# Gated token mixing followed by a 32-expert, top-four mixture of experts

A Trainium2 kernel in Tile, and a series of changes to it. Each change is traced through the code, then its result is given.

After mixing and routing, the kernel walks up to 42 units: 32 experts and `NOV` = 10 overflow units. Each unit is a `tc.Switch` on its block count, where arm 0 means no rows and arms 1 to 5 mean 128 to 384 rows. In `run`, SP loads weight piece p of the 24 into one of twelve `raws` buffers, 15 pieces ahead; `splitw` on ScalarE and VectorE turns it into a high and a low part, 4 pieces ahead; TensorE multiplies, and `yout` scatters the result through GpSimd. `find` copies a unit's row indices and gates from `idxT` and `gateT`: columns 0 to 7 come from the first `combine`, columns 8 to 255 from the tables that `start` fetches into `tlr` and `others` combines. The framework derives the semaphore waits that order the tile accesses, and the code order inside an arm decides which access comes first.

## The inputs

The reference program's inputs, by name, type and shape:

~~~text
x: float32 [1, 1024, 1024]
c: float32 [1, 1024]
ctx: float32 [1, 256, 1024]
c_ctx: float32 [1024]
w_mod: float32 [1, 1024, 6144]
b_mod: float32 [1, 6144]
norm1: float32 [1, 1024]
w_in: float32 [1, 1024, 3584]
sgu_ln: float32 [1, 4, 128]
sgu_w: float32 [1, 4, 128, 128]
sgu_b: float32 [1, 4, 128]
lb_fwd: float32 [2, 512]
lb_bwd: float32 [2, 512]
hgrn_norm: float32 [1, 512]
w_out: float32 [1, 1024, 1024]
norm2: float32 [1, 1024]
router_w: float32 [1, 1024, 32]
router_b: float32 [1, 32]
w1: float32 [1, 32, 1024, 2048]
b1: float32 [1, 32, 2048]
w2: float32 [1, 32, 1024, 1024]
b2: float32 [1, 32, 1024]
final_norm: float32 [1024]
~~~

## The kernel

This version passes the check below. Parts that the changes do not touch are left out, as marked.

~~~python
import math
from contextlib import ExitStack
import concourse.bass as bass
import concourse.tile as tile
from concourse import mybir
from concourse._compat import with_exitstack
F32 = mybir.dt.float32
F32R = mybir.dt.float32r
BF = mybir.dt.bfloat16
F16 = mybir.dt.float16
I32 = mybir.dt.int32
U32 = mybir.dt.uint32
U8 = mybir.dt.uint8
AF = mybir.ActivationFunctionType
OP = mybir.AluOpType
AX = mybir.AxisListType
ET = mybir.EngineType
PSUM = bass.MemoryType.PSUM
DRAM = bass.MemoryType.DRAM
D = 1024
T = 1024
CT = 256
H = 4
NE = 32
FF = 1024
EPS = 1e-6
NB = 3
CAP = NB * 128
NOV = (4 * T - 1) // CAP
ARMS = [(0, [])] + [(128 * (k // 2) + 64 * (k % 2), [(b, 128) for b in range(k // 2)] + [(k // 2, 64)] * (k % 2))
                    for k in range(2, 2 * NB + 1)]
LA = 4
WB = LA + 2
RAWB = 12
PRE = 4
LD = LA + RAWB - 1
NP = 24
ORDER = [(0, j, h) for j in range(4) for h in range(4)] + [(1, d, h) for h in range(4) for d in range(2)]
GLU7 = 7.0 / (1.0 + math.exp(-7.0 * 1.702))
def bcast(src, n, parts=128, off=0):
    return bass.AP(tensor=src.tensor, offset=src.offset + off, ap=[[0, parts], [1, n]])
def mm3(nc, out, a, b, first, last):
    (ah, al), (bh, bl) = a, b
    nc.tensor.matmul(out, ah, bh, start=first, stop=False)
    nc.tensor.matmul(out, ah, bl, start=False, stop=False)
    nc.tensor.matmul(out, al, bh, start=False, stop=last)
@with_exitstack
def body(ctx, tc, A, out, stop=None, dbg=None):
    nc = tc.nc
    consts = ctx.enter_context(tc.tile_pool(name="consts", bufs=1))
    dram = ctx.enter_context(tc.tile_pool(name="dram", bufs=1, space=DRAM))
    xor = consts.tile([128, 128], I32, name="xor")
    iot = consts.tile([128, 128], I32, name="iot")
    iop = consts.tile([128, 128], I32, name="iop")
# ... lines 55 to 57 left out
    ident = consts.tile([128, 128], F32, name="ident")
    nc.vector.tensor_scalar(ident, xor, 0, None, op0=OP.is_equal)
    ones = consts.tile([128, 128], F32, name="ones")
    nc.vector.memset(ones, 1.0)
    epsc = consts.tile([128, 1], F32, name="epsc")
    nc.vector.memset(epsc, EPS)
    h2d = dram.tile([T + 128, D], F32, name="h2d")
    x2d = dram.tile([T, D], F32, name="x2d")
    accd = [dram.tile([T + 128, 512], F32, name=f"accd{d}") for d in range(2)]
    yd = dram.tile([8, 128, T], F32, name="yd")
    tabs = [dram.tile([128 * NE * 8, 2], F32, name=f"tab{k}") for k in range(4)]
    modd = dram.tile([4, D], F32, name="modd")
    def pool(stack, name, bufs=1, side=None):
        kw = {} if side is None else dict(side=side)
        return stack.enter_context(tc.tile_pool(name=name, bufs=bufs, reuse_waits="tile", **kw))
    def split(p, raw, name, bufs):
        hi = p.tile(list(raw.shape), F32R, name=name + "_hi", bufs=bufs)
        lo = p.tile(list(raw.shape), F32R, name=name + "_lo", bufs=bufs)
        nc.scalar.activation(hi, raw, AF.Copy)
        nc.vector.tensor_tensor(lo, raw, hi, op=OP.subtract)
        return hi, lo
    rt = pool(ctx, "rt", side="right")
    b1hl = rt.tile([64, 2048], F32R, name="b1hl")
    b2hl = rt.tile([64, 1024], F32R, name="b2hl")
    itp = pool(ctx, "itp", side="right")
    def wsrc(e, i):
        kind, j, h = ORDER[i]
        src, n = (A["w1"], 4) if kind == 0 else (A["w2"], 2)
        if isinstance(e, int):
            r = src[e * n + j]
        else:
            r = src[bass.ds(e * n + j, 1)].rearrange("o p c -> (o p) c")
        return r[:, h * 1024:h * 1024 + 1024]
    with ExitStack() as f:
# ... lines 92 to 97 left out
        ps = fi.enter_context(tc.tile_pool(name="ps", bufs=1, space=PSUM))
        hpool = pool(fr, "hpool", side="right")
        S0 = itp.tile([128, 2, H * 128], F32, name="S0").rearrange("p d (h t) -> p d h t", h=H)
        it4 = [itp.tile([128, 2, 512], F32, name=f"itok{i}") for i in range(4)]
        itok = [it4[i // 2][:, i % 2] for i in range(8)]
        cT = small.tile([128, 8, 2], F32, name="cT")
        nc.sync.dma_start(cT, A["cT"])
        cs = small.tile([128, 8, 2], F32, name="cs")
        nc.scalar.activation(cs, cT, AF.Sigmoid)
        nc.vector.tensor_tensor(cs, cs, cT, op=OP.mult)
        gs = small.tile([128, 16, 2], F32, name="gs")
        lbt = small.tile([128, 2, 2, H], F32, name="lbt")
        lb = small.tile([128, 2, H], F32, name="lb")
        lb1 = small.tile([128, 2, H], F32, name="lb1")
        nlb1 = small.tile([128, 2, H], F32, name="nlb1")
        nc.scalar.dma_start(lbt, A["lb"])
        bmc = small.tile([128, 48], F32, name="bmc")
        nc.scalar.dma_start(bmc, A["bmc"])
        n2c = small.tile([128, 8], F32, name="n2c")
        nc.scalar.dma_start(n2c, A["n2c"])
        n1c = small.tile([128, 8], F32, name="n1c")
        nc.scalar.dma_start(n1c, A["n1"])
        lcol = small.tile([128, 32], F32, name="lcol")
        def late_sum(g, j):
            acc = g["macc"][j % 2]
            for kc in range(8):
                wm = g["wml"][kc % 2]
                nc.sync.dma_start(wm, A["wm"][4 + j][:, kc * 512:kc * 512 + 512])
                if kc == 0:
                    nc.vector.tensor_scalar(acc, wm, cs[:, kc, 0:1], None, op0=OP.mult)
                else:
                    nc.vector.scalar_tensor_tensor(acc, wm, cs[:, kc, 0:1], acc, op0=OP.mult, op1=OP.add)
            return acc
        def late_col(j, acc):
            p = ps.tile([128, 512], F32, name="lv", bufs=2)
            for m in range(4):
                nc.tensor.matmul(p[:, m:m + 1], acc[:, m * 128:m * 128 + 128], ones[:, 0:1], start=True, stop=True)
            nc.vector.tensor_tensor(lcol[:, j * 4:j * 4 + 4], p[:, 0:4], bmc[:, 16 + j * 4:20 + j * 4], op=OP.add)
        def late_rows(p_):
            c = lcol[:, 16:24]
            nc.vector.scalar_tensor_tensor(c, c, 1.0, n2c, op0=OP.add, op1=OP.mult)
            p = ps.tile([128, 512], F32, name="lv", bufs=2)
            nc.tensor.transpose(p[0:32, 0:128], lcol, ident)
            rows = p_.tile([32, 128], F32, name="rows")
            nc.scalar.activation(rows, p[0:32, 0:128], AF.Copy)
            nc.scalar.dma_start(modd.rearrange("a (b c) -> (a b) c", c=128), rows)
        def slab(g, h):
            raw = slabs.tile([128, 8, 128], F32, name="raw", bufs=2)
            nc.sync.dma_start(raw, A["wi"][g * 4 + h])
            return split(slabs, raw, "sl", 2)
        def proj(w, h, n, ev):
            nn = min(n, 512)
            for i in range(n // nn):
                p = ps.tile([128, 512], F32, name="pj", bufs=3)
                for kc in range(8):
                    mm3(nc, p[:, :nn], (w[0][:, kc], w[1][:, kc]),
                        (h[0][:, kc, i * nn:i * nn + nn], h[1][:, kc, i * nn:i * nn + nn]), kc == 0, kc == 7)
                ev(slice(i * nn, i * nn + nn), p[:, :nn])
        def mixw(p_, g, between=None):
            hi = p_.tile([128, H, 8, 128], F32R, name="wt_hi", bufs=1)
            if between:
                between()
            lo = p_.tile([128, H, 8, 128], F32R, name="wt_lo", bufs=1)
            for h in range(H):
                raw = slabs.tile([128, 8, 128], F32, name="raw", bufs=2)
                nc.sync.dma_start(raw, A["wi"][g * 4 + h])
                nc.scalar.activation(hi[:, h], raw, AF.Copy)
                nc.vector.tensor_tensor(lo[:, h], raw, hi[:, h], op=OP.subtract)
            return hi, lo
        def projt(w, h, tt):
            p = ps.tile([128, H, 128], F32, name="pj", bufs=3)
            s = slice(tt * 128, tt * 128 + 128)
            for kc in range(8):
                mm3(nc, p, (h[0][:, kc, s], h[1][:, kc, s]), (w[0][:, :, kc], w[1][:, :, kc]), kc == 0, kc == 7)
            return p
        def flat(x):
            return x.rearrange("p c t -> p (c t)")
        fc = ExitStack()
        hcp = pool(fc, "hcp")
        with ExitStack() as f0:
            first = pool(f0, "first")
            cxT = first.tile([128, 8, CT], F32, name="cxT")
            nc.sync.dma_start(cxT, A["ctxT"])
            wmr = [first.tile([128, 1024], F32, name=f"wmr{i}") for i in range(4)]
            def wmod(j, k2):
                raw = wmr[k2]
                nc.sync.dma_start(raw, A["wm"][j][:, k2 * 1024:k2 * 1024 + 1024])
                return raw
            sqs = [first.tile([128, 512], F32, name=f"sq{i}") for i in range(2)]
            mrows = [first.tile([4, 512], F32, name=f"mrow{i}") for i in range(2)]
            rb = first.tile([128, CT + T], F32, name="rb")
            xTh = first.tile([128, 8, 512], F32, name="xTh")
# ... lines 190 to 195 left out
            px = ps.tile([128, 2, 512], F32, name="o")
            pc = ps.tile([128, 512], F32, name="pj", bufs=3)
# ... lines 198 to 216 left out
            cs4 = first.tile([128, 8, 4], F32R, name="cs4")
            nc.scalar.activation(cs4[:, :, 0:2], cs, AF.Copy)
            nc.vector.tensor_tensor(cs4[:, :, 2:4], cs, cs4[:, :, 0:2], op=OP.subtract)
            csz = first.tile([128, 8, 4], F32, name="csz")
            nc.vector.memset(csz[:, :, 2:4], 0.0)
            nc.vector.tensor_copy(csz[:, :, 0:2], cs)
            pg = ps.tile([128, 16, 4], F32, name="pm", bufs=1)
            for j in range(4):
                p = ps.tile([128, 512], F32, name="lv", bufs=2)
# ... lines 226 to 248 left out
            hc = [hcp.tile([128, 8, CT], F32R, name=n) for n in ("hc_hi", "hc_lo")]
            hx = [hpool.tile([128, 8, T], F32R, name=n) for n in ("hx_hi", "hx_lo")]
            ky = [hcp.tile([128, H, CT], F32, name=f"ky{d}") for d in range(2)]
            for i, (xt, n, who, _) in enumerate(parts):
                s = slice(0, n) if i < 2 else slice(512, 1024)
                hi, lo = hc if i == 0 else hx
                for kc in range(8):
                    if i and kc % 2:
                        nc.scalar.activation(xt[kc], xt[kc], AF.Identity, scale=gs[:, 8 + kc, who:who + 1],
                                             bias=gs[:, kc, who:who + 1])
# ... lines 259 to 268 left out
        with ExitStack() as f1:
            cp = pool(f1, "cp")
            wi = mixw(cp, 5)
            ictx = cp.tile([128, 2, 512], F32, name="ictx")
# ... lines 273 to 276 left out
            for d in range(2):
                fs = cp.tile([128, H, CT], F32, name="fs")
                ind = cp.tile([128, H, CT], BF, name="ind")
                dc = cp.tile([128, H, CT], F32, name="dc")
                end = slice(CT - 1, CT) if d == 0 else slice(0, 1)
                src = slice(1, CT) if d == 0 else slice(0, CT - 1)
                dst = slice(0, CT - 1) if d == 0 else slice(1, CT)
                nc.vector.memset(ind, 0.0)
                nc.vector.memset(ind[:, :, end], 1.0)
# ... lines 286 to 296 left out
            zr = cp.tile([128, D], F32, name="kt")
# ... lines 298 to 304 left out
            for src, c, dst in [(A["b1"], j, b1hl) for j in range(4)] + [(A["b2"], j, b2hl) for j in range(2)]:
                c = slice(c * 512, c * 512 + 512)
                bt = cp.tile([64, 512], F32, name="kt", bufs=1)
                nc.scalar.dma_start(bt[0:32], src[:, c])
# ... lines 309 to 311 left out
                bh = cp.tile([64, 512], F32R, name="bh", bufs=1)
# ... lines 313 to 315 left out
            for tt in range(2, 8):
                if tt in (4, 6):
                    d = tt // 2 - 2
                    kt = cp.tile([128, H, 2, 128], F32, name="kt", bufs=1)
                    for h2 in range(0, H, 2):
                        p = ps.tile([128, 2, 2, 128], F32, name="pm", bufs=1)
# ... lines 322 to 325 left out
                    p = ps.tile([128, H, 128], F32, name="pm", bufs=1)
# ... lines 327 to 333 left out
        with ExitStack() as f1:
            gp = pool(f1, "gp")
            g = {}
            def tiles():
                g["vt"] = gp.tile([128, 8, H, 128], F32, name="vt")
                g["u"] = [gp.tile([128, T], F32, name=f"u{i}") for i in range(H)]
                g["z"] = gp.tile([128, 4, 128], F32, name="z")
                g["wml"] = [gp.tile([128, 512], F32, name=f"wml{i}") for i in range(2)]
                g["macc"] = [gp.tile([128, 512], F32, name=f"macc{i}") for i in range(2)]
            def gate(h):
                u = g["u"][h]
                proj(slab(0, h), hx, T, lambda s, p: nc.scalar.activation(u[:, s], p, AF.Gelu_apprx_tanh))
# ... lines 346 to 351 left out
            swT = gp.tile([128, H, 128], F32, name="swT")
            nc.scalar.dma_start(swT, A["swT"])
            sb = gp.tile([128, H, 128], F32, name="sb")
            nc.scalar.dma_start(sb, bcast(A["sb"], 512))
            sln = gp.tile([128, H], F32, name="sln")
            nc.scalar.dma_start(sln, A["sln"])
            mv = gp.tile([128, 8, H, 2], F32, name="mv")
            accs = {0: late_sum(g, 0)}
            for tt in range(8):
# ... lines 361 to 365 left out
                st = gp.tile([128, H, 6], F32, name="bst", bufs=2)
# ... lines 367 to 369 left out
            rs = gp.tile([128, 8, H], F32, name="rs")
# ... lines 371 to 374 left out
            for h in range(H):
# ... lines 376 to 378 left out
                for t4 in range(0, 8, 4):
                    p = ps.tile([128, 4, 128], F32, name="lv", bufs=2)
# ... lines 381 to 392 left out
        LV = (1, 2, 4, 8, 16, 32, 64)
        with ExitStack() as f1:
            bp = pool(f1, "bp")
            hn = bp.tile([128, H], F32, name="hn")
            nc.scalar.dma_start(hn, A["hn"])
            mlv = bp.tile([128, 7, 128], U8, name="mlv")
            t0 = bp.tile([128, 128], I32, name="t0")
# ... lines 400 to 402 left out
            def projections(h):
                q = bp.tile([128, T], F32, name="q", bufs=2)
                ga = bp.tile([128, 2, T], F32, name="ga", bufs=2)
                proj(slab(2, h), hx, T, lambda s, p: nc.scalar.activation(q[:, s], p, AF.Copy))
                for d in range(2):
                    proj(slab(3 + d, h), hx, T, lambda s, p: nc.scalar.activation(ga[:, d, s], p, AF.Sigmoid))
                return q, ga
            def ch(x, c):
                return x[:, c * 128:c * 128 + 128]
            def core(h, q, ga):
                KB = bp.tile([128, 2, T], F32, name="KB")
                QA = bp.tile([128, 2, T], F32, name="QA")
                GC = bp.tile([128, 2, T], F32, name="GC")
                S = bp.tile([128, 8, 128], F32, name="S")
# ... lines 417 to 421 left out
                def scores(K, Q, i):
                    for c4 in range(0, 8, 4):
                        p = ps.tile([128, 4, 128], F32, name="lv", bufs=2)
                        for c in range(4):
                            nc.tensor.matmul(p[:, c], ch(K, c4 + c), ch(Q, c4 + c), start=True, stop=True)
                        if i is None:
                            nc.scalar.activation(S[:, c4:c4 + 4], p, AF.Copy)
                        else:
                            nc.vector.copy_predicated(S[:, c4:c4 + 4],
                                                      mlv[:, i].unsqueeze(1).to_broadcast([128, 4, 128]), p)
                K = bp.tile([128, T], F32, name="K", bufs=2)
# ... lines 433 to 436 left out
                for i, hf in enumerate(LV):
                    nb = T // (2 * hf)
                    def vw(x):
                        return x.rearrange("p (b two f) -> p b two f", two=2, f=hf)
                    K = bp.tile([128, T], F32, name="K", bufs=2)
                    Q = bp.tile([128, T], F32, name="Q", bufs=2)
# ... lines 443 to 454 left out
                sg = bp.tile([128, T], F32, name="sg")
                def evg(s, p):
                    nc.scalar.activation(sg[:, s], p, AF.Sigmoid)
                    nc.vector.tensor_tensor(sg[:, s], sg[:, s], p, op=OP.mult)
                proj(slab(6, h), hx, T, evg)
                st = ga.rearrange("p d (c t) -> p d c t", t=128)
                for d in range(2):
                    kt = bp.tile([128, 8, 128], F32, name="kt")
                    order = list(range(8)) if d == 0 else list(range(7, -1, -1))
                    nc.vector.tensor_copy(st[:, d, order[0]], S0[:, d, h])
                    for half in range(2):
                        cs4 = order[half * 4:half * 4 + 4]
                        p = ps.tile([128, 4, 128], F32, name="lv", bufs=2)
# ... lines 468 to 470 left out
                        p = ps.tile([128, 4, 128], F32, name="pm", bufs=1)
                        for n, c in enumerate(cs4):
                            if half == 1 and n == 3:
                                break
                            nc.tensor.matmul(p[:, n], kt[:, half * 4 + n], itok[c][:, h * 128:h * 128 + 128],
# ... lines 476 to 479 left out
                o = ps.tile([128, 8, 128], F32, name="o")
# ... lines 481 to 485 left out
                sq = bp.tile([128, T], F32, name="K", bufs=2)
                r = bp.tile([128, T], F32, name="Q", bufs=2)
                nc.scalar.activation(sq, of, AF.Square)
                for i in range(2):
                    s = slice(i * 512, i * 512 + 512)
                    p = ps.tile([128, 512], F32, name="lv", bufs=2)
                    nc.tensor.matmul(p, ones, sq[:, s], start=True, stop=True)
# ... lines 493 to 502 left out
            who = wop.tile([128, 8, D], F32R, name="wo_hi")
            wlo = wop.tile([128, 8, D], F32R, name="wo_lo")
            for kc in range(8):
                raw = slabs.tile([128, 8, 128], F32, name="raw", bufs=2)
# ... lines 507 to 509 left out
            def yload(tt):
                y = [slabs.tile([128, 8, 128], t, name=n, bufs=2) for t, n in ((F32, "raw"), (F32R, "sl_hi"), (F32R, "sl_lo"))]
                k = slice(0, 8 if tt > 1 else 7)
                nc.sync.dma_start(y[0][:, k], yd[k, :, tt * 128:tt * 128 + 128].rearrange("k p t -> p k t"))
                return y
            def ysplit(tt, y):
                yr, yh, yl = y
                k = slice(0, 8 if tt > 1 else 7)
                nc.scalar.activation(yh[:, k], yr[:, k], AF.Copy)
                nc.vector.tensor_tensor(yl[:, k], yr[:, k], yh[:, k], op=OP.subtract)
                if tt < 2:
                    y = r[:, tt * 128:tt * 128 + 128]
                    nc.scalar.activation(yh[:, 7], y, AF.Copy)
                    nc.vector.tensor_tensor(yl[:, 7], y, yh[:, 7], op=OP.subtract)
            def products(y, n, ks, pp):
                yr, yh, yl = y
                sn = slice(n * 512, n * 512 + 512)
                for kc in ks:
                    mm3(nc, pp[n], (yh[:, kc], yl[:, kc]), (who[:, kc, sn], wlo[:, kc, sn]), kc == 0, kc == 7)
            def banks(tt):
                return [ps.tile([128, 512], F32, name="lv" if tt % 2 else "pj", bufs=2 + (tt + 1) % 2) for n in range(2)]
# ... lines 531 to 536 left out
        idxT = rt.tile([128, NE * 8 + 8], I32, name="idxT")
        gateT = rt.tile([128, NE * 8 + 8], F32, name="gateT")
        iotf = rt.tile([128, 128], F32, name="iotf")
        nc.vector.tensor_copy(iotf, iot)
        iopf = rt.tile([128, 128], F32, name="iopf")
        nc.vector.tensor_copy(iopf, iop)
        pmod = rt.tile([64, 128], F32, name="pmod")
        nc.vector.tensor_copy(pmod[0:32], iopf[0:32])
        nc.vector.tensor_scalar(pmod[32:64], iopf[32:64], -32.0, None, op0=OP.add)
        nbi = rt.tile([1, NE + NOV], I32, name="nbi")
        rest = rt.tile([1, 1], I32, name="rest")
        ngi = rt.tile([1, NE + NOV], I32, name="ngi")
        eovi = rt.tile([1, NOV], I32, name="eovi")
        ebi = rt.tile([1, NOV], I32, name="ebi")
        eovf = rt.tile([64, NOV], F32, name="eovf")
        dum = rt.tile([128, 1], F32, name="dum")
# ... lines 553 to 555 left out
    with fi, fw:
        op = pool(fw, "op", 2)
        mods = op.tile([128, 3072], F32, name="mods", bufs=1)
        nc.scalar.dma_start(mods, bcast(modd, 3072))
        rw = op.tile([128, 8, NE], F32, name="rw", bufs=1)
        nc.scalar.dma_start(rw, A["rw"])
        rb = op.tile([128, NE], F32, name="rb2", bufs=1)
        nc.scalar.dma_start(rb, bcast(A["rb"], NE))
        selt = op.tile([128, 8, NE], BF, name="selt", bufs=1)
        oh = op.tile([128, 8, 4, NE], F32, name="oh", bufs=1)
        mx = op.tile([128, 8, 8], F32, name="mx", bufs=1)
        ix = op.tile([128, 8, 8], U32, name="ix", bufs=1)
        ixf = op.tile([128, 8, 4], F32, name="ixf", bufs=1)
        tri = op.tile([128, 128], BF, name="tri", bufs=1)
        nc.vector.tensor_tensor(tri, iopf, iotf, op=OP.is_lt)
        onesb = op.tile([128, 128], BF, name="onesb", bufs=1)
        nc.vector.memset(onesb, 1.0)
        tok1 = op.tile([128, 8], F32, name="tok1", bufs=1)
        nc.vector.tensor_scalar(tok1, iotf[:, 0:8], 128.0, 1.0, op0=OP.mult, op1=OP.add)
        nc.vector.tensor_tensor(tok1, tok1, iopf[:, 0:8], op=OP.add)
        e8 = op.tile([128, NE], F32, name="e8", bufs=1)
        nc.vector.tensor_scalar(e8, iotf[:, 0:NE], 8.0, float(NB), op0=OP.mult, op1=OP.add)
        ucol = op.tile([128, 3], F32, name="ucol", bufs=1)
        nc.vector.tensor_scalar(ucol[:, 1:2], iopf[:, 0:1], float(NB), None, op0=OP.mult)
        nc.vector.tensor_scalar(ucol[:, 2:3], iopf[:, 0:1], -float(CAP), -float(CAP), op0=OP.mult, op1=OP.add)
        tot = op.tile([128, 9, NE], F32, name="tot", bufs=1)
        nc.vector.memset(tot[:, 0], 0.0)
        x2s, h2s, hTs, lgs, xrs = {}, {}, {}, {}, {}
        def add(tt, n):
            if n == 0:
                x2s[tt] = op.tile([128, D], F32, name="x2")
            x2, sn = x2s[tt], slice(n * 512, n * 512 + 512)
            nc.vector.tensor_tensor(x2[:, sn], pps[tt][n], mods[:, sn], op=OP.mult)
            nc.vector.tensor_tensor(x2[:, sn], x2[:, sn], xrs[tt][:, sn], op=OP.add)
        def square(tt):
            s = slice(tt * 128, tt * 128 + 128)
            x2, xr = x2s[tt], xrs.pop(tt)
            nc.sync.dma_start(x2d[s], x2)
            ss = op.tile([128, 4], F32, name="ss")
            nc.scalar.activation(xr, x2, AF.Square, accum_out=ss[:, 0:1])
            nc.scalar.activation(ss[:, 1:2], ss[:, 0:1], AF.Sqrt, scale=1.0 / D, bias=epsc)
            return ss
        def norm(tt, ss):
            s = slice(tt * 128, tt * 128 + 128)
            x2 = x2s.pop(tt)
            nc.vector.reciprocal(ss[:, 2:3], ss[:, 1:2])
            h2 = h2s[tt] = op.tile([128, D], F32, name="h2")
            for n in range(2):
                sn = slice(n * 512, n * 512 + 512)
                nc.vector.scalar_tensor_tensor(h2[:, sn], x2[:, sn], ss[:, 2:3], mods[:, 2048 + n * 512:2560 + n * 512],
                                               op0=OP.mult, op1=OP.mult)
                nc.vector.tensor_tensor(h2[:, sn], h2[:, sn], mods[:, 1024 + n * 512:1536 + n * 512], op=OP.add)
            nc.sync.dma_start(h2d[s], h2)
        def turn(tt):
            hT = hTs[tt] = op.tile([128, 8, 128], F32, name="hT")
            h2 = h2s.pop(tt)
            for g in range(2):
                p = ps.tile([128, 4, 128], F32, name="pj", bufs=3) if g else ps.tile([128, 8, 128], F32, name="o")
                for i in range(4):
                    nc.tensor.transpose(p[:, i], h2[:, (g * 4 + i) * 128:(g * 4 + i) * 128 + 128], ident)
                nc.scalar.activation(hT[:, g * 4:g * 4 + 4], p[:, 0:4], AF.Copy)
        def score(tt):
            hT = hTs.pop(tt)
            p = ps.tile([128, 512], F32, name="pm", bufs=1)
            for kc in range(8):
                nc.tensor.matmul(p[0:NE, :128], rw[:, kc], hT[:, kc], start=kc == 0, stop=kc == 7)
            lgs[tt] = op.tile([NE, 128], F32, name="lgT")
            nc.scalar.activation(lgs[tt], p[0:NE, :128], AF.Copy)
        def choose(tt):
            p = ps.tile([128, 512], F32, name="pm", bufs=1)
            nc.tensor.transpose(p[:, :NE], lgs.pop(tt), ident[0:NE, 0:NE])
            lg = op.tile([128, NE], F32, name="lg")
# ... lines 628 to 633 left out
            sl = op.tile([128, NE], F32, name="sl")
            nc.vector.tensor_reduce(sl, oh[:, tt].rearrange("p k e -> p e k"), axis=AX.X, op=OP.add)
            nc.vector.tensor_copy(selt[:, tt], sl)
        def place(tt):
            p = ps.tile([128, 512], F32, name="pm", bufs=1)
            nc.tensor.matmul(p[:, 0:NE], tri, selt[:, tt], start=True, stop=True)
            nc.tensor.matmul(p[:, NE:2 * NE], onesb, selt[:, tt], start=True, stop=True)
            c = op.tile([128, 6, 4], F32, name="c")
            ci = op.tile([128, 4, 4], I32, name="ci")
            val = op.tile([128, 4, 2], F32, name="val")
# ... lines 644 to 647 left out
            pos = op.tile([128, NE], F32, name="pos")
# ... lines 649 to 664 left out
        raws = [itp.tile([128, 2, 512], F32, name=f"itok{i}") for i in range(PRE)]
        xrow = [itp.tile([128, 2, 512], F32, name="S0").rearrange("p a b -> p (a b)")]
        fm = ExitStack()
        fm.enter_context(tc.manual_schedule())
        for tt in range(9):
            v = tt - 1
            if tt < 8:
                xrs[tt] = op.tile([128, D], F32, name="xr")
# ... lines 673 to 685 left out
            if tt < 8:
                add(tt, 0)
                if 2 <= tt < 2 + PRE:
                    nc.sync.dma_start(raws[tt - 2], wsrc(0, tt - 2))
                products(ys[tt], 1, range(4) if tt else (7,), pps[tt])
            if v >= 0:
# ... lines 692 to 706 left out
        whis = [whp.tile([128, 2, 512], F32R, name=f"whi{i}") for i in range(WB)]
        wlos = [whp.tile([128, 2, 512], F32R, name=f"wlo{i}") for i in range(WB)]
        for i in range(2):
            nc.scalar.activation(whis[i], raws[i], AF.Copy)
            nc.vector.tensor_tensor(wlos[i], raws[i], whis[i], op=OP.subtract)
        def fetch(tl, c):
            for k in range(4):
                nc.scalar.dma_start(tl[k], tabs[k].rearrange("(p c) v -> p c v", p=128)[:, c])
        def combine(tl, tk, c):
            nc.vector.tensor_tensor(tl[0], tl[0], tl[1], op=OP.add)
            nc.vector.tensor_tensor(tl[2], tl[2], tl[3], op=OP.add)
            nc.vector.tensor_tensor(tl[0], tl[0], tl[2], op=OP.add)
            nc.vector.tensor_scalar(tk, tl[0][:, :, 0], 0.0, dum, op0=OP.is_equal, op1=OP.mult)
            nc.vector.scalar_tensor_tensor(idxT[:, c], tl[0][:, :, 0], -1.0, tk, op0=OP.add, op1=OP.add)
            nc.vector.tensor_copy(gateT[:, c], tl[0][:, :, 1])
        tl = [op.tile([128, 8, 2], F32, name=f"tl{k}", bufs=1) for k in range(4)]
        tk = op.tile([128, 8], F32, name="tk", bufs=1)
        fetch(tl, slice(0, 8))
        cnt = tot[:, 8]
        u = iopf[:, 0:1]
        nov = op.tile([128, NE], F32, name="nov", bufs=1)
# ... lines 728 to 730 left out
        ovi = op.tile([128, NE], F32, name="ovi", bufs=1)
        nc.vector.tensor_tensor_scan(ovi, ones[:, 0:NE], nov, 0.0, OP.mult, OP.add)
        ovs = op.tile([128, NE], F32, name="ovs", bufs=1)
        nc.vector.tensor_tensor(ovs, ovi, nov, op=OP.subtract)
        q = op.tile([128, 3, NE], F32, name="q", bufs=1)
        nc.vector.tensor_scalar(q[:, 0], ovi, u, None, op0=OP.is_le)
        own = op.tile([128, NE], F32, name="own", bufs=1)
# ... lines 738 to 742 left out
        cols = op.tile([128, 3], F32, name="cols", bufs=1)
        nc.vector.tensor_reduce(cols, q, axis=AX.X, op=OP.add)
        eovc = op.tile([128, 64], F32, name="eovc", bufs=1)
        nc.vector.tensor_scalar(eovc, ones[:, 0:64], cols[:, 0:1], float(NE - 1), op0=OP.mult, op1=OP.min)
        p = ps.tile([128, 512], F32, name="pm", bufs=1)
# ... lines 748 to 750 left out
        nbf = op.tile([1, NE + NOV], F32, name="nbf", bufs=1)
        call = op.tile([1, NE + NOV], F32, name="call", bufs=1)
# ... lines 753 to 760 left out
        ngf = op.tile([1, NE + NOV], F32, name="ngf", bufs=1)
        nc.vector.tensor_scalar(ngf, nbf, 1.0, None, op0=OP.is_gt)
        for j in range(2, NB):
            nc.vector.scalar_tensor_tensor(ngf, nbf, 2.0 * j - 1.0, ngf, op0=OP.is_gt, op1=OP.add)
        nc.vector.tensor_copy(ngi, ngf)
        two = slice(NE - 1, NE + 1)
        last = op.tile([1, 2, 2], F32, name="last", bufs=1)
        nc.vector.tensor_scalar(last[:, 0], nbf[:, NE:NE + 2], 0.0, float(len(ARMS) - 1), op0=OP.is_equal, op1=OP.mult)
        nc.vector.scalar_tensor_tensor(last[:, 1], nbf[:, two], 0.0, last[:, 0], op0=OP.is_gt, op1=OP.mult)
        nc.vector.tensor_scalar(rest, nbf[:, NE + 1:NE + 2], 0.0, None, op0=OP.is_gt)
        nc.vector.tensor_tensor(nbf[:, two], nbf[:, two], last[:, 1], op=OP.add)
        nc.vector.tensor_copy(nbi, nbf)
        combine(tl, tk, slice(0, 8))
        nc.gpsimd.indirect_dma_start(out=xrow[0], out_offset=None, in_=h2d[:],
                                     in_offset=bass.IndirectOffsetOnAxis(ap=idxT[:, 0:1], axis=0))
        if stop == "rt":
            tl = [op.tile([128, 248, 2], F32, name=f"tl{k}", bufs=1) for k in range(4)]
            tk = op.tile([128, 248], F32, name="tk", bufs=1)
            fetch(tl, slice(8, 256))
            combine(tl, tk, slice(8, 256))
        fm.close()
    if stop == "rt":
        nc.sync.dma_start(dbg[0:128, 0:264], idxT.bitcast(F32))
        nc.sync.dma_start(dbg[0:128, 264:528], gateT)
        nc.sync.dma_start(dbg[130:131, 0:NOV], ebi.bitcast(F32))
        nc.sync.dma_start(dbg[128:192, 0:NOV], eovf)
        nc.sync.dma_start(dbg[128:129, 16:16 + NE + NOV], nbi.bitcast(F32))
        for s in range(0, T, 128):
            nc.sync.dma_start(out[s:s + 128], h2d[s:s + 128])
        return
    with ExitStack() as f:
        wp = pool(f, "wp")
        xp = pool(f, "xp")
        tp = pool(f, "tp", 2)
        ps = f.enter_context(tc.tile_pool(name="ps3", bufs=1, space=PSUM))
        f.enter_context(tc.manual_schedule())
        ENG = (ET.PE, ET.Activation, ET.DVE, ET.Pool, ET.SP)
        NU = NE + NOV
        raws += [wp.tile([128, 2, 512], F32, name=f"raw{i}") for i in range(PRE, RAWB)]
        prep = [dict(idx=xp.tile([128, NB], I32, name=f"idx{v}"), gate=xp.tile([128, NB], F32, name=f"gate{v}"),
                     x0=xp.tile([128, 8, 256], F32R, name=f"x0{v}"), sel=xp.tile([64, 128], F32R, name=f"sel{v}"),
                     selt=xp.tile([64, 128], F32R, name=f"selt{v}")) for v in range(2)]
        for v in range(2):
            nc.vector.tensor_scalar(prep[v]["selt"], pmod, -1.0, None, op0=OP.is_equal)
        xrow += [xp.tile([128, D], F32, name=f"xr{b}") for b in range(1, NB)]
        xbt = [None] + [xp.tile([128, 8, 256], F32R, name=f"xbt{b}") for b in range(1, NB)]
        abt = [xp.tile([128, 8, 256], F32R, name=f"abt{b}") for b in range(NB)]
        dsig = xp.tile([128, 1], F32, name="dsig")
        eidx, ebase, nbv, ngv = {}, {}, {}, {}
        G4 = (slice(0, 4), slice(4, 8))
        def eload(u):
            if NE <= u < NU:
                eidx[u] = nc.values_load(eovi[0:1, u - NE:u - NE + 1], engines=(ET.SP,), min_val=0, max_val=NE - 1)
                ebase[u] = nc.values_load(ebi[0:1, u - NE:u - NE + 1], engines=(ET.DVE,), min_val=0,
                                          max_val=NE * 8 + 8 - NB)
        def load(u, i, more=True):
            if i >= NP and not more:
                nc.sync.dma_start(raws[(u * NP + i) % RAWB][0:1, 0, 0:8], A["b2"][0:1, 0:8])
                return
            if i >= NP:
                u, i = u + 1, i - NP
            if u >= NU:
                return
            nc.sync.dma_start(raws[(u * NP + i) % RAWB], wsrc(u if u < NE else eidx[u], i))
        def splitw(u, i, more=True):
            if i >= NP and not more:
                return
            if i >= NP:
                u, i = u + 1, i - NP
            if u >= NU:
                return
            n = u * NP + i
            nc.scalar.activation(whis[n % WB], raws[n % RAWB], AF.Copy)
            nc.vector.tensor_tensor(wlos[n % WB], raws[n % RAWB], whis[n % WB], op=OP.subtract)
        def find(u):
            q = prep[u % 2]
            c = slice(u * 8, u * 8 + NB) if u < NE else bass.ds(ebase[u], NB)
            nc.vector.tensor_copy(q["idx"], idxT[:, c])
            nc.vector.tensor_copy(q["gate"], gateT[:, c])
            if u:
                gather(u, 0)
            else:
                nload(0)
            if NB > 1:
                for k in tc.Switch({ET.Pool: ngv[u]}, NB):
                    for b in range(1, k + 1):
                        gather(u, b)
        def bias(u):
            q = prep[u % 2]
            e = float(u) if u < NE else eovf[0:64, u - NE:u - NE + 1]
            nc.vector.tensor_scalar(q["sel"], pmod, e, None, op0=OP.is_equal)
            nc.vector.tensor_scalar(q["selt"][:, 0:64], pmod[:, 0:64], e, None, op0=OP.is_equal)
        def gather(u, b):
            nc.gpsimd.indirect_dma_start(
                out=xrow[b], out_offset=None, in_=h2d[:],
                in_offset=bass.IndirectOffsetOnAxis(ap=prep[u % 2]["idx"][:, b:b + 1], axis=0))
        def xpose(x, g):
            p = ps.tile([128, 4, 128], F32, name="t", bufs=2)
            for i in range(4):
                nc.tensor.transpose(p[:, i], x[:, (g * 4 + i) * 128:(g * 4 + i) * 128 + 128], ident)
            return p
        def halves(dst, k, n, p):
            nc.scalar.activation(dst[:, k, 0:n], p, AF.Copy)
            nc.vector.tensor_tensor(dst[:, k, n:2 * n], p, dst[:, k, 0:n], op=OP.subtract)
        def run(u, arm, more):
# ... lines 866 to 871 left out
            def mm(i, b, n):
                kind, j, h = ORDER[i]
                hi, lo = whis[(u * NP + i) % WB], wlos[(u * NP + i) % WB]
                if h == 0:
                    acc[kind, j, b] = ps.tile([128, 512], F32, name="g", bufs=6)
# ... lines 877 to 888 left out
            def evac(j, b, n):
                p = acc[0, j, b]
                r = slice(0, n)
                if n == 64:
                    o = tp.tile([64, 512], F32, name="o", bufs=1)
                    nc.scalar.activation(o, p[64:128], AF.Copy)
                    nc.vector.tensor_tensor(o, p[0:64], o, op=OP.add)
                    p = o
                s = tp.tile([128, 256], F32, name="s", bufs=NB)
                m = tp.tile([128, 256], F32, name="m", bufs=NB)
                nc.scalar.activation(s[r], p[r, 0:256], AF.Gelu_apprx_sigmoid)
                nc.vector.tensor_scalar(m[r], p[r, 256:512], 8.0, -6.0, op0=OP.min, op1=OP.max)
                act[j, b] = s, m
            def evac2(j, b, n):
                s, m = act[j, b]
                r = slice(0, n)
                nc.vector.scalar_tensor_tensor(s[r], s[r], GLU7, m[r], op0=OP.min, op1=OP.mult)
                act[j, b] = s
            def turn(j, b, n):
                p = ps.tile([128, 4, 128], F32, name="t", bufs=2)
                tps[j, b] = p
                for i in range(2):
                    nc.tensor.transpose(p[:, i, 0:n], act[j, b][0:n, i * 128:i * 128 + 128], ident[0:n, 0:n])
            def turned(j, b, n):
                p = tps.pop((j, b))
                halves(abt[b], slice(2 * j, 2 * j + 2), n, p[:, 0:2, 0:n])
            def yout(d, b, n):
                p = acc[1, d, b]
                y = tp.tile([128, 512], F32, name="y", bufs=6)[0:n]
# ... lines 918 to 920 left out
                else:
                    nc.scalar.activation(y, p[64:128], AF.Copy)
                    nc.vector.tensor_tensor(y, p[0:64], y, op=OP.add)
                    nc.vector.tensor_scalar(y, y, g, None, op0=OP.mult)
                nc.gpsimd.indirect_dma_start(
                    out=accd[d][:], out_offset=bass.IndirectOffsetOnAxis(ap=q["idx"][0:n, b:b + 1], axis=0),
                    in_=y, in_offset=None, compute_op=OP.add)
            xt = None
            for i in range(NP):
                load(u, i + LD, more)
                if i in (4, 8, 12, 16):
                    for b, n in blocks:
                        evac(i // 4 - 1, b, n)
                if i in (8, 12, 16, 20):
                    turned(i // 4 - 2, *blocks[-1])
                if u == 0 and i == 2:
                    others()
                    for r in (2, 1):
                        load(0, RAWB - r)
                if more:
                    if i == 9:
                        find(u + 1)
                    if i == 11:
                        bias(u + 1)
                    if i in (21, 23):
                        halves(prep[nv]["x0"], G4[i // 2 - 10], 128, xt)
                splitw(u, i + LA, more)
                if i == 23:
                    for b, n in blocks:
                        yout(0, b, n)
                if i in (4, 8, 12, 16):
                    for b, n in blocks:
                        evac2(i // 4 - 1, b, n)
                for b, n in blocks:
                    if i == 0 and b + 1 < len(blocks):
                        pp = [xpose(xrow[b + 1], g) for g in range(2)]
                        n1 = blocks[b + 1][1]
# ... lines 958 to 966 left out
                        xt = xpose(xrow[0], i // 2 - 9)
            for b, n in blocks:
                yout(1, b, n)
        def ahead(u):
            if u < NU:
                for i in range(RAWB):
                    load(u, i)
                find(u)
                bias(u)
                for i in range(LA):
                    splitw(u, i)
                    if RAWB + i < LD:
                        load(u, RAWB + i)
                for g in range(2):
                    halves(prep[u % 2]["x0"], G4[g], 128, xpose(xrow[0], g))
        tlr = [raws[RAWB - 2 + k // 2][:, k % 2, 0:2 * (NE - 1) * 8].rearrange("p (c v) -> p c v", v=2)
               for k in range(4)]
        tkr = tp.tile([128, 512], F32, name="y", bufs=6)[:, 0:(NE - 1) * 8]
        def others():
            combine(tlr, tkr, slice(8, NE * 8))
        def start():
            find(0)
            for i in range(PRE, RAWB - 2):
                load(0, i)
            bias(0)
            for g in range(2):
                halves(prep[0]["x0"], G4[g], 128, xpose(xrow[0], g))
            for i in range(LA):
                if i > 1:
                    splitw(0, i)
                if RAWB + i < LD:
                    load(0, RAWB + i)
            fetch(tlr, slice(8, NE * 8))
        def top(u):
            return (len(ARMS) - 1) * (2 if u in (NE - 1, NE) else 1)
        def nload(u):
            if u < NU:
                nbv[u] = nc.values_load(nbi[0:1, u:u + 1], engines=ENG, min_val=0, max_val=top(u))
                ngv[u] = nc.values_load(ngi[0:1, u:u + 1], engines=(ET.Pool,), min_val=0, max_val=NB - 1)
        def unit(u):
            eload(u + 1)
            nload(u + 1)
            n = top(u)
            for arm in tc.Switch({e: nbv[u] for e in ENG}, n + 1):
                if arm >= len(ARMS):
                    run(u, arm - len(ARMS) + 1, False)
                elif arm:
                    run(u, arm, u + 1 < NU)
                elif u < NE:
                    for i in range(NP - LD + 2 * (u == 0)):
                        nc.sync.dma_start(raws[i % RAWB][0:1, 0, 0:8], A["b2"][0:1, 0:8])
                    if u == 0:
                        others()
                    ahead(u + 1)
        start()
        for u in range(NE + 1):
            unit(u)
        rv = nc.values_load(rest, engines=ENG, min_val=0, max_val=1)
        for arm in tc.Switch({e: rv for e in ENG}, 2):
            if arm:
                for u in range(NE + 1, NU):
                    unit(u)
    with ExitStack() as f:
        fp = pool(f, "fp")
        x3s = [fp.tile([128, D], F32, name=f"x3{t}") for t in range(8)]
        g2b = fp.tile([128, D], F32, name="g2b")
        fnb = fp.tile([128, D], F32, name="fnb")
        sums = [fp.tile([128, D], F32, name=f"sum{t}") for t in range(8)]
# ... lines 1035 to 1041 left out
        for t in range(8):
# ... lines 1043 to 1045 left out
            ss = fp.tile([128, 4], F32, name="ss3", bufs=4)
# ... lines 1047 to 1051 left out
def _layout(i):
    import numpy as np
    L = {}
# ... lines 1055 to 1077 left out
def kernel(**inputs):
# ... lines 1079 to 1082 left out
    L = _layout({k: np.asarray(v) for k, v in inputs.items()})
    A = {k: nc.dram_tensor(f"in_{k}_dram", v.shape, mybir.dt.from_np(v.dtype), kind="ExternalInput").ap()
         for k, v in L.items()}
    out = nc.dram_tensor("out_0_dram", (T, D), F32, kind="ExternalOutput").ap()
# ... lines 1087 to 1091 left out
~~~

## The check

Each version is built for the chip and then run in the instruction-level simulator with its race detector on. The run must end, and the outputs must be finite and agree with the reference within bounds. A version can fail by a data race (a PSUM bank conflict among them), a semaphore race, a deadlock, NaN or inf, wrong values, a read of memory that it has not written, or a refusal by the build. The simulator fills memory that was never written with NaN and refuses most reads of bytes that still belong to an earlier tile. Tile gives a tile its slot at its first write; tiles of one tag take their slots in the order in which the code first writes them, while other ready work may be reordered; a deadlock over slots is found when the kernel is built.

## Change 1, to the kernel above

~~~diff
--- before.py
+++ after.py
@@ -979,14 +979,14 @@
                         load(u, RAWB + i)
                 for g in range(2):
                     halves(prep[u % 2]["x0"], G4[g], 128, xpose(xrow[0], g))
-        tlr = [raws[RAWB - 2 + k // 2][:, k % 2, 0:2 * (NE - 1) * 8].rearrange("p (c v) -> p c v", v=2)
+        tlr = [tp.tile([128, 512], F32, name="y", bufs=6)[:, 0:2 * (NE - 1) * 8].rearrange("p (c v) -> p c v", v=2)
                for k in range(4)]
         tkr = tp.tile([128, 512], F32, name="y", bufs=6)[:, 0:(NE - 1) * 8]
         def others():
             combine(tlr, tkr, slice(8, NE * 8))
         def start():
             find(0)
-            for i in range(PRE, RAWB - 2):
+            for i in range(PRE, RAWB):
                 load(0, i)
             bias(0)
             for g in range(2):
@@ -1013,7 +1013,7 @@
                 elif arm:
                     run(u, arm, u + 1 < NU)
                 elif u < NE:
-                    for i in range(NP - LD + 2 * (u == 0)):
+                    for i in range(NP - LD):
                         nc.sync.dma_start(raws[i % RAWB][0:1, 0, 0:8], A["b2"][0:1, 0:8])
                     if u == 0:
                         others()
~~~

The four `tlr` tables move from `raws[10]` and `raws[11]` to `y` tiles of `tp`, `start` now loads `raws[10]` and `raws[11]` too, and arm 0 of unit 0 drops two filler DMAs. Two things are to be checked: whether the six `y` slots serve `tlr`, `tkr` and every `yout` in all arms, and whether the Switch tolerates differing SP DMA counts between arm 0 and `run`, with its loads at step 2.

Each table view covers `2 * (NE - 1) * 8` = 496 of a `y` tile's 512 columns, and `tkr` covers 248 of a fifth. Five of six slots are taken. `others()` reads them at step 2 of `run`, or in arm 0, which calls no `yout`. The first `yout` comes at step 23; it fills one `y`, scatters it and needs no second tile. So even arm 5, with three blocks and six `yout` calls, can advance on the sixth slot alone, each call waiting only for an earlier scatter. No circle over slots can close.

Arm 0 of unit 0 issues 9 fillers plus 12 + 3 loads, 24 in all; `run` issues 24 + 2. No printed line waits for a number of DMAs, and for `u >= NE` arm 0 already issues none beside 24 in `run`. Both arms end with pieces 0 to 14 of unit 1 loaded. The step 2 loads rewrite `raws[10]` and `raws[11]` with the pieces `start` put there, before `splitw` reads them at steps 6 and 7.

Verdict: it passes the check.

Result: the version passed the check.

## Change 2, on top of change 1

~~~diff
--- before.py
+++ after.py
@@ -933,10 +933,8 @@
                         evac(i // 4 - 1, b, n)
                 if i in (8, 12, 16, 20):
                     turned(i // 4 - 2, *blocks[-1])
-                if u == 0 and i == 2:
+                if u == 0 and i == 5:
                     others()
-                    for r in (2, 1):
-                        load(0, RAWB - r)
                 if more:
                     if i == 9:
                         find(u + 1)
@@ -986,7 +984,7 @@
             combine(tlr, tkr, slice(8, NE * 8))
         def start():
             find(0)
-            for i in range(PRE, RAWB):
+            for i in range(PRE, RAWB - 2):
                 load(0, i)
             bias(0)
             for g in range(2):
~~~

In `run` for unit 0, `others()` moves from step 2 to step 5 and the two loads after it go, while `start` loads `raws` only up to index `RAWB - 3`. Two things are to be checked: whether `others` fills `idxT` and `gateT` before `find(1)` at step 9, and whether `raws[10]` and `raws[11]` hold unit 0's weights before `splitw` reads them at steps 6 and 7.

`others()` at step 5 stands before `find(u + 1)` at step 9. Its `combine` writes columns 8 to 255 of `idxT` and `gateT` on VectorE, and `find(1)` copies columns 8 to 10 on VectorE too. The tables lie in `y` tiles, so no weight buffer is involved. The first place holds.

`start` loads pieces 4 to 9 into `raws[4]` to `raws[9]`, then pieces 12 to 14 into `raws[0]` to `raws[2]`. Step i of `run` loads piece i + 15, so steps 0 to 6 fill `raws[3]` to `raws[9]`. Piece 22, the first to land in `raws[10]`, is issued at step 7.

Step 6 already calls `splitw(0, 10)`, whose `nc.scalar.activation(whis[n % WB], raws[n % RAWB], AF.Copy)` reads `raws[10]`. The writers earlier in the code stand in other arms, such as `ahead(1)` in arm 0, and do not execute on this path. The bytes still belong to front-stage tiles, and the read is refused. `raws[11]` has the same fault one step later. A chip would multiply stale bytes as weights.

Verdict: it reads memory that it has not written, or goes out of bounds.

Result: the version read memory that it had not written, or went out of bounds.

~~~text
RuntimeError: Attempt to read data for sbuf tensor raw10_5407 (id: 509) accessed memory that's potentially conflicting with
  - mods_4177 (line 558, id: 342)
  - raw_4935 (line 511, id: 435)
~~~

## Change 3, on top of change 1

~~~diff
--- before.py
+++ after.py
@@ -933,10 +933,8 @@
                         evac(i // 4 - 1, b, n)
                 if i in (8, 12, 16, 20):
                     turned(i // 4 - 2, *blocks[-1])
-                if u == 0 and i == 2:
+                if u == 0 and i == 5:
                     others()
-                    for r in (2, 1):
-                        load(0, RAWB - r)
                 if more:
                     if i == 9:
                         find(u + 1)
~~~

In `run` for unit 0, `others()` moves from step 2 to step 5, and the two loads of `raws[10]` and `raws[11]` that followed it are removed. Two things are to be checked: whether the loads in `start` alone fill `raws[10]` and `raws[11]` before `splitw` reads them, and whether `others` finishes with `tlr` and `tkr` in time for `find(1)` and for `yout`'s `y` slots.

In the version it starts from, `start` runs `for i in range(PRE, RAWB)`, so SP loads pieces 4 to 11 and fills `raws[10]` and `raws[11]` whole before the Switch. `splitw(0, 10)` reads at step 6 and `splitw(0, 11)` at step 7. The next writers are `load(0, 22)` at step 7 and `load(0, 23)` at step 8, each after its buffer's reader in code order. The removed loads only repeated pieces already there, so the first place holds. `run` now issues 24 SP DMAs, and arm 0 issues 9 + 15 = 24.

`tlr` is four `y` tiles written by `fetch` in `start`, and on a path through `run` nothing else writes them before step 5. There `combine` fills columns 8 to 255 of `idxT` and `gateT` on VectorE. `find(1)` at step 9 copies columns 8 to 10, four steps later on the same engine.

With `tkr`, five of the six `y` slots are taken. The first `yout` stands at step 23, and each call needs one `y` until its scatter ends, so the sixth slot alone lets all six calls of arm 5 proceed.

Verdict: it passes the check.

Result: the version passed the check.

## Change 4, on top of change 3

~~~diff
--- before.py
+++ after.py
@@ -933,8 +933,6 @@
                         evac(i // 4 - 1, b, n)
                 if i in (8, 12, 16, 20):
                     turned(i // 4 - 2, *blocks[-1])
-                if u == 0 and i == 5:
-                    others()
                 if more:
                     if i == 9:
                         find(u + 1)
~~~

The call of `others()` at step 5 of `run` for unit 0 is removed, which leaves the call in arm 0 of `unit(0)`. Two things are to be checked: whether the `y` slots of `tlr` and `tkr` are released in time for `yout`, and whether `idxT` and `gateT` columns from 8 on are written before `find(1)` when unit 0 takes a nonzero arm.

`fetch` in `start` writes the four `tlr` tiles, and `tkr` is first written in `others()`, now only in arm 0. That takes five of the six `y` slots in arm 0, and four in arms 1 to 5. Each `yout` holds one `y` until its scatter ends, so the slots left keep every arm moving, and the build finds no deadlock. The first `yout` stands at step 23 in any case.

`combine(tl, tk, slice(0, 8))` writes columns 0 to 7 of `idxT` and `gateT`. Columns 8 to 255 come from `combine(tlr, tkr, slice(8, NE * 8))`, and the one remaining call of `others()` sits under `elif u < NE`, in arm 0. When expert 0 has rows, unit 0 enters `run`, and that call is never executed.

Step 9 of `run` still calls `find(1)`. With `c = slice(8, 11)`, `nc.vector.tensor_copy(q["idx"], idxT[:, c])` reads columns that nothing has written. The copy from `gateT` has the same fault but stands one line later, so `idxT` is met first. A chip would gather unit 1's rows by stale indices.

Verdict: it reads memory that it has not written, or goes out of bounds.

Result: the version read memory that it had not written, or went out of bounds.

~~~text
RuntimeError: Attempt to read data for sbuf tensor idxT_4155 (id: 330) accessed memory that's uninitialized
~~~
